# A change to a kernel

A Trainium2 kernel in Tile. Each change is traced through the code before it is run; then its result is given, and at the end why.

## The inputs

From the reference program:

~~~python
D_MODEL = 1024
BATCH = 1
SEQ = 256
DEPTH = 2
HEAD_DIM = 64
NSA_HEADS = 8
NSA_KV_GROUPS = 2
NSA_HPG = NSA_HEADS // NSA_KV_GROUPS
MOBA_HEADS = 8
CMP_STRIDE = 16
CMP_LEN = 2 * CMP_STRIDE
CMP_HIDDEN = 128
SEL_BLOCK = 64
SEL_TOPK = 16
WINDOW = 512
MOBA_BLOCK = 256
MOBA_TOPK = 3
Q_CHUNK = 128
ROPE_THETA = 10000.0
D_FF = -(-8 * D_MODEL // (3 * 256)) * 256
NEG = -1e30
FORCE_SCORE = 1e4
NSA_QW = NSA_HEADS * HEAD_DIM
NSA_KVW = NSA_KV_GROUPS * HEAD_DIM
NSA_GATEW = NSA_HEADS * 3
MOBA_W = MOBA_HEADS * HEAD_DIM
BRANCH_GATEW = 2 * D_MODEL
IN_SPLITS = (NSA_QW, NSA_KVW, NSA_KVW, NSA_KVW, NSA_KVW, NSA_KVW, NSA_KVW, NSA_GATEW, MOBA_W, MOBA_W, MOBA_W, BRANCH_GATEW)
IN_COLS = NSA_QW + 6 * NSA_KVW + NSA_GATEW + 3 * MOBA_W + BRANCH_GATEW
kernel_name = "nsa_moba_gated_hybrid_trunk"
_drawn_inputs = setup_inputs
def setup_inputs(seed: int = 0) -> dict:
    key = jax.random.key(seed)
    ks = jax.random.split(key, 24)
    def nrm(k, shape, s):
        return jax.random.normal(k, shape, jnp.float32) * s
    L, D, DH = DEPTH, D_MODEL, HEAD_DIM
    positions = (jnp.arange(SEQ, dtype=jnp.int32)[None, :] +
                 jax.random.randint(ks[2], (BATCH, 1), 0, 1024, dtype=jnp.int32)).astype(jnp.int32)
    return {
        "x": nrm(ks[0], (BATCH, SEQ, D), 1.0),
        "c": nrm(ks[1], (BATCH, D), 1.0),
        "positions": positions,
        "w_ada": nrm(ks[3], (L, D, 6 * D), 0.5 * D ** -0.5),
        "b_ada": nrm(ks[4], (L, 6 * D), 0.02),
        "norm_mix": 1.0 + nrm(ks[5], (L, D), 0.02),
        "norm_ffn": 1.0 + nrm(ks[6], (L, D), 0.02),
        "w_in": nrm(ks[7], (L, D, IN_COLS), D ** -0.5),
        "nsa_q_gain": 1.0 + nrm(ks[8], (L, DH), 0.02),
        "nsa_k_gain": 1.0 + nrm(ks[9], (L, DH), 0.02),
        "nsa_cmp_pe": nrm(ks[10], (L, CMP_LEN, DH), 0.1),
        "nsa_cmp_k_w1": nrm(ks[11], (L, CMP_LEN * DH, CMP_HIDDEN), (CMP_LEN * DH) ** -0.5),
        "nsa_cmp_k_w2": nrm(ks[12], (L, CMP_HIDDEN, DH), CMP_HIDDEN ** -0.5),
        "nsa_cmp_v_w1": nrm(ks[13], (L, CMP_LEN * DH, CMP_HIDDEN), (CMP_LEN * DH) ** -0.5),
        "nsa_cmp_v_w2": nrm(ks[14], (L, CMP_HIDDEN, DH), CMP_HIDDEN ** -0.5),
        "moba_q_gain": 1.0 + nrm(ks[15], (L, DH), 0.02),
        "moba_k_gain": 1.0 + nrm(ks[16], (L, DH), 0.02),
        "w_up_nsa": nrm(ks[17], (L, NSA_QW, D), NSA_QW ** -0.5),
        "w_up_moba": nrm(ks[18], (L, MOBA_W, D), MOBA_W ** -0.5),
        "w_out": nrm(ks[19], (L, D, D), D ** -0.5),
        "w_ffn_in": nrm(ks[20], (L, D, 2 * D_FF), D ** -0.5),
        "w_ffn_out": nrm(ks[21], (L, D_FF, D), D_FF ** -0.5),
    }
def setup_inputs(seed=0):
    import zlib
    import numpy as np
    out = dict(_drawn_inputs(seed))
    spreads = {}
    factors = {'norm_mix': 8.0,
     'norm_ffn': 6.443,
     'nsa_q_gain': 8.0,
     'nsa_k_gain': 8.0,
     'nsa_cmp_pe': 8.0,
     'moba_q_gain': 8.0,
     'moba_k_gain': 8.0}
    for name, (base, spread) in spreads.items():
        noise = np.random.default_rng([zlib.crc32(name.encode()), seed]).standard_normal(out[name].shape)
        drawn = base * np.exp(spread * noise) if base else spread * noise
        out[name] = __import__('jax').numpy.asarray(drawn.astype(out[name].dtype))
    for name, factor in factors.items():
        out[name] = (out[name] * factor).astype(out[name].dtype)
    return out
~~~

## The kernel

This version passes the check below. Parts that the changes do not touch are left out, as marked.

~~~python
import random
from collections import deque
import concourse.bass as bass
import concourse.tile as tile
from concourse import mybir
from concourse.masks import make_identity
F32 = mybir.dt.float32
F32R = mybir.dt.float32r
BF16 = mybir.dt.bfloat16
I32 = mybir.dt.int32
AF = mybir.ActivationFunctionType
ALU = mybir.AluOpType
AX = mybir.AxisListType
PSUM = bass.MemoryType.PSUM
P = 128
NEG = -1e30
EPS = 1e-6
# ... lines 18 to 43 left out
        self.kind, self.view, self.slot, self.name, self.dt = kind, view, kind.slots[0], name, dt
# ... lines 45 to 56 left out
        self.before, self.ops = {}, []
class Ref:
    def __init__(self, val, fn, part=None):
        self.val, self.fn, self.part = val, fn, part
# ... lines 61 to 67 left out
    def rearrange(self, *s, **k):
        return self._do(lambda a: a.rearrange(*s, **k))
    def bitcast(self, dt):
        return self._do(lambda a: a.bitcast(dt))
    def to_broadcast(self, s):
        return self._do(lambda a: a.to_broadcast(s))
    def of(self, part):
        return self if part is None else Ref(self.val, self.fn, (self.part or ()) + (part,))
def AP(x):
    return x.ap() if isinstance(x, Ref) else x
# ... lines 78 to 82 left out
class Op:
    def __init__(self, no, alts, key):
# ... lines 85 to 89 left out
        self.func, self.loads, self.forms, self.paced, self.then, self.loose = None, None, None, False, None, False
# ... lines 91 to 93 left out
OVER = {"PE": 0.0, "DVE": 0.08, "ACT": 0.1, "POOL": 0.0, "SP": 0.0, "Q": 0.0}
LAT = {"PE": 0.24, "DVE": 0.09, "ACT": 0.09, "POOL": 0.2, "SP": 0.0, "Q": 0.0}
TABLES = ((AF.Exp, AF.Tanh), (AF.Sin,), (AF.Silu, AF.Sin, AF.Tanh), (AF.Ln,))
SETS = {"exp_and_others": (AF.Exp, AF.Tanh), "silu_and_others": (AF.Silu, AF.Sin, AF.Tanh),
        "natural_log_exp_and_others": (AF.Ln, AF.Exp)}
SIZE = {F32: 4, F32R: 4, BF16: 2, I32: 4}
class Program:
# ... lines 101 to 106 left out
    FLAT, STICK = (P, P), 20.0
    filler, zeros = None, None
    BIAS = {"DVE": 0.8, "POOL": 0.5}
# ... lines 110 to 112 left out
    def slots(self, kind, aps, cells=None, psum=False):
        self.kinds[kind] = Kind([Slot(a, cells[i] if cells else [Cell()]) for i, a in enumerate(aps)], psum)
    def val(self, kind, view=lambda a: a, dt=None, spare=False):
        k = self.kinds[kind]
        v = Val(k, view, kind, dt)
        v.spare = spare
        k.queue.append(v)
        self.allvals.append(v)
        return Ref(v, lambda a: a)
# ... lines 122 to 207 left out
    def order(self):
# ... lines 209 to 216 left out
        for v in self.allvals:
            if v.ops:
                v.left, v.end, v.placed = v.ops, 0.0, False
                v.kind.queue.append(v)
# ... lines 221 to 226 left out
        dma = 0.0
        ready = [op for op in self.ops if not npred[op.no]]
        out = []
        eps = {"PE": 0.08, "DVE": 0.05, "ACT": 0.05, "POOL": 0.05, "SP": 0.0, "Q": 0.0}
# ... lines 231 to 234 left out
        def place(op):
            t = 0.0
            picks = []
            for v in op.acc:
                if not v.placed and v not in op.new:
                    parked.setdefault(id(v), []).append(op)
                    aside.add(op)
# ... lines 242 to 245 left out
            for v in op.new:
                k = v.kind
                i = taken.get(id(k), 0)
                taken[id(k)] = i + 1
                if k.queue[i] is not v:
                    if i == 0:
                        parked.setdefault(id(v), []).append(op)
                        aside.add(op)
# ... lines 254 to 273 left out
        while left:
# ... lines 275 to 280 left out
            for op in ready:
                if "SP" in op.alts and not op.loose and op.no != loads[0] and (
                        op.paced or self.ops[loads[0]].stage == "lead"):
# ... lines 284 to 328 left out
            for v, s in zip(op.new, picks):
                v.kind.queue.popleft()
                v.slot, v.placed = s, True
                ready += parked.pop(id(v), ())
                if v.kind.queue:
                    ready += parked.pop(id(v.kind.queue[0]), ())
# ... lines 335 to 351 left out
            if op.bytes:
                free[e] = t + c
                if e == "SP":
                    rate, rest = (412e3, 1.75) if op.stage == "lead" else (self.RATE, self.REST)
                    dma = max(dma, t + c + 0.1) + op.bytes / rate
                    end = dma + rest
# ... lines 358 to 370 left out
            if e == "SP":
                issued.add(op.no)
# ... lines 373 to 384 left out
    def fill(self, t0, t1):
# ... lines 386 to 388 left out
        t0 = max(t0, self.ended[z.first.no] + LAT["DVE"])
# ... lines 390 to 396 left out
        op = Op(-1, {"PE": (n * cost, [lambda: self.nc.tensor.matmul(
            bank.rearrange("p (a b) -> p a b", b=P), AP(zs), AP(zs)[:, None, :].to_broadcast([P, 4, P]),
# ... lines 399 to 417 left out
    def replay(self, steps, seed):
        rng = random.Random(seed)
        free = dict.fromkeys(LAT, 0.7)
        start, end, by = [], [], []
        dma, table, form, gaps = 0.0, (), self.FLAT, []
        for i, (e, op, c, deps) in enumerate(steps):
# ... lines 424 to 445 left out
            by.append(who)
            free[e] = t + c - OVER[e]
            if e == "SP":
# ... lines 449 to 453 left out
                dma = max(dma, t + c + 0.1) + op.bytes / 412e3 + pause
                end.append(dma + 1.9)
# ... lines 456 to 458 left out
        for gap, i in gaps:
            n = 0
            while i >= 0 and n < 14:
                no = steps[i][1].no
                to[no] = max(to.get(no, 0.0), min(gap, 3.0))
                j, n = by[i], n + 1
# ... lines 465 to 491 left out
class Engines:
# ... lines 493 to 495 left out
    def raw(self, eng, cost, fn, reads, writes):
        self.p.op({eng: (cost, [fn])}, reads, writes)
    @staticmethod
    def _psum(*rs):
        return any(isinstance(r, Ref) and r.val.kind.psum for r in rs)
    def _vec(self, engs, n, two, fn, reads, writes, psum=False, extra=0.0):
        alts = {}
        for e in engs:
            if e == "DVE":
                per = n if (two or psum) else n / 2
                alts[e] = (0.155 + per / 960 + extra, [lambda: fn(self.nc.vector)])
            else:
                alts[e] = (0.5 + n * (2.7e-3 if two else 2.0e-3) + extra, [lambda: fn(self.nc.gpsimd)])
        self.p.op(alts, reads, writes)
    def tt(self, out, a, b, op, engs=("DVE",), late=(), extra=0.0):
        self._vec(engs, cols(out), True, lambda v: v.tensor_tensor(AP(out), AP(a), AP(b), op=op),
                  [a, b, *late], [out], extra=extra)
    def stt(self, out, a, s, b, op0, op1, accum=None):
        kw = {} if accum is None else {"accum_out": accum}
        n = cols(out)
        self._vec(("DVE",), n, True,
                  lambda v: v.scalar_tensor_tensor(AP(out), AP(a), AP(s), AP(b), op0=op0, op1=op1,
                                                   **{k: AP(x) for k, x in kw.items()}),
                  [a, s, b], [out] + list(kw.values()))
    def ttr(self, out, a, b, op0, op1, init, accum, scale=1.0):
        self._vec(("DVE",), cols(out), True,
                  lambda v: v.tensor_tensor_reduce(AP(out), AP(a), AP(b), AP(scale), AP(init), op0, op1, AP(accum)),
                  [a, b, init, scale], [out, accum])
    def ts(self, out, a, s1, s2, op0, op1=None, engs=("DVE",)):
        kw = {} if op1 is None else {"op1": op1}
        self._vec(engs, cols(out), False,
                  lambda v: v.tensor_scalar(AP(out), AP(a), AP(s1), AP(s2), op0=op0, **kw),
                  [a, s1, s2], [out], psum=self._psum(a),
                  extra=0.12 if self._psum(a) and isinstance(s1, Ref) else 0.0)
    def copy(self, out, a, engs=("DVE",)):
        self._vec(engs, cols(out), False, lambda v: v.tensor_copy(AP(out), AP(a)), [a], [out], psum=self._psum(a))
    def reduce(self, out, a, op, negate=False):
        kw = {"negate": True} if negate else {}
        self._vec(("DVE",), cols(a), True, lambda v: v.tensor_reduce(AP(out), AP(a), op=op, axis=AX.X, **kw),
                  [a], [out])
    def recip(self, out, a):
        self._vec(("DVE",), cols(out), True, lambda v: v.reciprocal(AP(out), AP(a)), [a], [out])
    def act(self, out, a, func, scale=None, bias=None, accum=None, late=()):
        kw, reads = {}, [a]
        c = (0.17 if self._psum(a) else 0.215) + cols(out) / 1200
        if scale is not None:
            kw["scale"] = scale
            reads.append(scale)
            c += 0.08 if isinstance(scale, Ref) else 0.0
        if bias is not None:
            kw["bias"] = bias
            reads.append(bias)
            c += 0.08
        writes = [out]
        if accum is not None:
            kw["accum_out"] = accum
            writes.append(accum)
            c += 0.1
        op = self.p.op({"ACT": (c, [lambda: self.nc.scalar.activation(AP(out), AP(a), func,
                                                                      **{k: AP(x) for k, x in kw.items()})])},
                       reads + list(late), writes)
        if any(func in x for x in TABLES):
            op.func = func
            if self.table is not None and func in self.table.loads:
                op.preds[self.table.no] = self.table
            self.funcs.append(op)
# ... lines 562 to 568 left out
    def evac(self, out, a):
        n = cols(out)
        self.p.op({"ACT": (0.17 + n / 1200, [lambda: self.nc.scalar.activation(AP(out), AP(a), AF.Copy)]),
                   "DVE": (0.155 + n / 960, [lambda: self.nc.vector.tensor_copy(AP(out), AP(a))])}, [a], [out])
    def mm(self, out, lhsT, rhs, start, stop, cost=None):
        if cost is None:
            n = cols(rhs)
            full = str(AP(lhsT).dtype) == str(F32)
            cost = (4 * n / 2400 + 0.006) if full else n / 2400 + 0.0135
        op = self.p.op({"PE": (cost, [lambda: self.nc.tensor.matmul(AP(out), AP(lhsT), AP(rhs), start=start,
                                                                    stop=stop)])}, [lhsT, rhs], [out])
        self.formed(op, AP(lhsT).shape[0], AP(out).shape[0])
# ... lines 581 to 584 left out
    def term(self, out, lhsT, rhs, first):
# ... lines 586 to 590 left out
        def go():
            v.gone += 1
            self.nc.tensor.matmul(AP(out), AP(lhsT), AP(rhs), start=first, stop=v.gone == v.terms)
        n = cols(rhs)
        full = str(AP(lhsT).dtype) == str(F32)
        cost = (4 * n / 2400 + 0.006) if full else n / 2400 + 0.0135
        self.formed(self.p.op({"PE": (cost, [go])}, [lhsT, rhs], [out], term=s), P, P)
    def tr(self, out, a, ident):
        op = self.p.op({"PE": (0.109, [lambda: self.nc.tensor.transpose(AP(out), AP(a), AP(ident))])}, [a, ident], [out])
        self.formed(op, AP(a).shape[0], P)
    def dma(self, out, src, q="SP", least=60000):
        o = AP(out)
        n = SIZE[o.dtype]
        for d in o.shape:
            n *= d
        n = max(n, least)
        eng = {"SP": self.nc.sync, "ACT": self.nc.scalar}[q]
        return self.p.op({q: (0.43 if q == "SP" else 0.15, [lambda: eng.dma_start(AP(out), AP(src))])},
                         [src], [out], nbytes=n)
# ... lines 610 to 623 left out
def trunk_kernel(tc, pools, A):
    nc = tc.nc
    cp, ps, dr = pools
    L = A["w_in"].shape[0]
    D = A["x"].shape[-1]
    S = A["x"].shape[-2]
    DH = 64
    NT = S // P
    KD = D // P
    DFF = A["w_ffn_out"].shape[1]
    KF = DFF // P
    x_in = A["x"].rearrange("b s d -> (b s) d")
    out = A["out"].rearrange("b s d -> (b s) d")
    R = Program(nc)
    E_ = Engines(R)
    tt, stt, ttr, ts, act, evac, mm, tr, dma = (E_.tt, E_.stt, E_.ttr, E_.ts, E_.act, E_.evac, E_.mm, E_.tr, E_.dma)
    def tiles(kind, n, shape, dt=F32):
        R.slots(kind, [cp.tile(list(shape), dt, name=f"{kind}{i}", tag=f"{kind}{i}") for i in range(n)])
    def const(name, shape, dt=F32):
        tiles(name, 1, shape, dt)
        return R.val(name)
    banks = [ps.tile([P, 512], F32, name=f"bank{i}", tag=f"bank{i}") for i in range(8)]
    bc = [[Cell()] for _ in range(8)]
    R.filler = [(c[0], b) for c, b in zip(bc, banks)]
    for kind, ids in (("acc", (0, 1, 2)), ("s", (3, 4)), ("y", (5,)), ("t", (6, 7)), ("n", (0, 1, 2, 3, 4, 5))):
        R.slots(kind, [banks[i] for i in ids], [bc[i] for i in ids], psum=True)
# ... lines 650 to 652 left out
    def arena(kind, ids, spare=(), inturn=False):
        def fresh(i):
            return lambda dt: cp.tile([P, 2048], dt, name=f"{kind}{i}", tag=f"big{i}")
        R.kinds[kind] = Kind([Slot(first, [big[i]], fresh(i), i in spare) for i in ids], inturn=inturn)
    arena("raw", (0, 1, 2, 11), (11,))
    arena("lraw", (0, 1, 2, 17))
    arena("hi", (3, 4, 5, 15, 12), (15, 12))
    arena("lo", (6, 7, 8, 16, 13), (16, 13))
    arena("hp", (9, 10))
    arena("hd", (11,))
# ... lines 663 to 668 stand in the diff
    tiles("aw", 3, [P, 1024])
    tiles("gbc", 1, [P, 1024])
    tiles("grow", 1, [8, P])
    R.slots("gd", [dr.tile([8, P], F32, name="gd0", tag="gd0")])
    tiles("tmp", 6, [P, 512])
    tiles("at", 3, [P, 512])
# ... lines 675 to 677 left out
    tiles("w2", 2, [P, DH])
# ... lines 679 to 682 left out
        if tag not in R.kinds:
            tiles(tag, bufs, [P, n])
        return R.val(tag)
    def v3(t, b):
        return t.rearrange("p (a b) -> p a b", b=b)
    ident = const("ident", [P, P])
# ... lines 689 to 695 stand in the diff
    vecs = const("vecs", [P, NV + 35])
    rows = const("rows", [P, 256 * L])
    posi = vecs.of("pos")[:, NV:NV + 3].bitcast(I32)
    inv = vecs.of("inv")[:, NV + 3:NV + 35]
    gvec = [rows.of("g")[:, 256 * l:256 * (l + 1)] for l in range(L)]
    normT = vecs.of("norm")[:, :2 * L * KD].rearrange("p (a l k) -> p a l k", a=2, l=L)
    bT = vecs.of("b")[:, 2 * L * KD:8 * L * KD].rearrange("p (l s k) -> p l s k", l=L, s=6)
    peT = vecs.of("pe")[:, 8 * L * KD:NV].rearrange("p (l j) -> p l j", l=L)
    sincos = const("sincos", [P, 2, 3, 32])
    nsin = const("nsin", [P, 3, 2, 32])
    maskf = const("maskf", [P, 2 * P])
    zb = R.zeros = const("zb", [P, P], BF16)
    maskc = const("maskc", [P, NT, 256], BF16)
    rowv = const("rowv", [P, 1])
    hk = const("hk", [P, 64])
    hv = const("hv", [P, 128])
    kbd_tok = const("kbd_tok", [64, 128])
    vbd = [const(f"vbd{u}", [P, 128]) for u in range(2)]
    kbd = const("kbd", [P, 64])
    def pool_memset(v, val, eng="POOL"):
        e = {"POOL": nc.gpsimd, "DVE": nc.vector}[eng]
        E_.raw(eng, 0.2, lambda: e.memset(AP(v), val), [], [v])
    ada, mods = {}, {}
    def ada_tiles(l):
        if l not in ada:
            r, mod = {}, {}
            for nm, kind in (("m", 0), ("f", 3)):
                v = const(f"mod_{nm}{l}", [P, 2, KD])
                mod[kind] = v
                r["sh_" + nm] = v[:, 0]
# ... lines 726 to 734 stand in the diff
            b, nv = bT[:, :, kind], normT[:, a]
            stt(b, b, 1.0, nv, ALU.add, ALU.mult)
            ts(b, b, 2.0, None, ALU.mult)
# ... lines 738 to 744 stand in the diff
            if nm in ("m", "f"):
                kind = {"m": 0, "f": 3}[nm]
                for k in range(KD):
# ... lines 748 to 753 stand in the diff
            kind = {"g_m": 2, "g_f": 5}[nm]
            gcol = small(KD, "gcol", 2)
# ... lines 756 to 761 stand in the diff
    ada_due = [0.0]
    def modulation(l, nm):
        while nm + "_done" not in ada.get(l, {}):
            next(ada_it)
        return ada[l]["A_" + nm], ada[l]["sh_" + nm]
    def gate(l, nm):
        while nm + "_col" not in ada.get(l, {}):
            next(ada_it)
        gcol = ada[l][nm + "_col"]
        row, gd, bt = R.val("grow"), R.val("gd"), R.val("t")
        was, R.boost = R.boost, 300.0
        tr(bt[:KD, :P], gcol, ident)
        evac(row, bt[:KD, :P])
        dma(gd, row, least=0).loose = True
        g = ada[l][nm] = R.val("gbc")
        dma(g, gd.rearrange("k p -> (k p)")[None, :].to_broadcast([P, D]), least=0).loose = True
        R.boost = was
# ... lines 779 to 786 left out
    def split_unit(raw, kt, n, spare=False):
# ... lines 788 to 790 left out
        raw = raw[:, :w]
        with R.ahead():
            act(hi, raw, AF.Copy)
            tt(lo, raw, hi.bitcast(F32), ALU.subtract)
# ... lines 795 to 798 left out
    def load_unit(src, kt, n, whole=False, spare=False):
        raw = R.val("raw", spare=spare)
        if len(src.shape) == 3:
            for j in range(2):
                dma(raw.of(j)[:, :kt * n].rearrange("p (k j n) -> p k j n", k=kt, j=2)[:, :, j],
                    src[:, j].rearrange("(k p) n -> p k n", p=P))
        else:
            dma(raw[:, :kt * n].rearrange("p (k n) -> p k n", k=kt), src.rearrange("(k p) n -> p k n", p=P))
        ada_pace(PACE[0])
        if whole:
            u = Unit()
            u.whole, u.kt, u.n = raw[:, :kt * n].rearrange("p (k n) -> p k n", k=kt), kt, n
            return u
        return split_unit(raw, kt, n, spare)
    def mm3(o, xs, wh, wl, first):
        xh, xl = xs[:2]
        E_.term(o, xh, wh, first)
        E_.term(o, xh, wl, False)
        E_.term(o, xl, wh, False)
    def part(o, xs, u, k0, first):
        for k in range(u.kt):
            if u.whole is not None:
                E_.term(o[:, :u.n], xs[k0 + k][2], u.whole[:, k], first and k == 0)
                continue
            mm3(o[:, :u.n], xs[k0 + k], u.hi[:, k], u.lo[:, k], first and k == 0)
    def split_into(hi, lo, src, scale=None):
        if scale is None:
            act(hi, src, AF.Copy)
            tt(lo, src, hi.bitcast(F32), ALU.subtract)
        else:
            act(hi, src, AF.Copy, scale=scale)
            stt(lo, src, scale, hi.bitcast(F32), ALU.mult, ALU.subtract)
        return [(hi[:, j * P:(j + 1) * P], lo[:, j * P:(j + 1) * P]) for j in range(4)]
    def quarter(v, i, *path):
# ... lines 833 to 843 stand in the diff
        s2 = small(2, "ssx2")
        b, r = small(1, "ssx"), small(1, "rx")
        for i in range(2):
            xi, si, xo = x[t].of(i)[:, i * 512:(i + 1) * 512], s2.of(i)[:, i:i + 1], xr[i]
            R.op({"ACT": (0.84, [(lambda o, a, b: lambda: nc.scalar.activation(AP(o), AP(a), AF.Square, accum_out=AP(b)))
                                 (xo, xi, si)]),
                  "DVE": (0.77, [(lambda o, a, b: lambda: nc.vector.scalar_tensor_tensor(
                      AP(o), AP(a), 1.0, AP(a), op0=ALU.mult, op1=ALU.mult, accum_out=AP(b)))(xo, xi, si)])},
                 [xi], [xo, si])
            if i == 0:
                ts(b, si, 1.0 / D, EPS, ALU.mult, ALU.add)
        s1 = s2.of(1)[:, 1:2]
        if log:
            act(r, s1, AF.Ln, scale=1.0 / D, bias=b)
            act(r, r, AF.Exp, scale=-0.5)
        else:
            ts(r, s1, 1.0 / D, b, ALU.mult, ALU.add)
            E_.raw("POOL", 0.75, lambda: nc.gpsimd.tensor_tensor(AP(r), AP(r), AP(mhalf), op=ALU.pow), [r, mhalf], [r])
        return xr, r
    def table_soon(name):
        R.boost = 1000.0
        E_.preload(name)
        R.boost = 0.0
    def h_norm(t, log=True):
        xr, r = h_rstd(t, log)
        for i in range(2):
            xi, xo = x[t].of(i)[:, i * 512:(i + 1) * 512], xr[i]
            R.op({"ACT": (0.72, [(lambda o, a: lambda: nc.scalar.activation(AP(o), AP(a), AF.Copy, scale=AP(r)))(xo, xi)]),
                  "DVE": (0.45, [(lambda o, a: lambda: nc.vector.tensor_scalar(AP(o), AP(a), AP(r), None, op0=ALU.mult))
# ... lines 873 to 886 left out
    def h_chain_(t, Am, SHm):
        R.stage = R.stage[:1] + "h"
# ... lines 889 to 891 left out
        for half in range(2):
# ... lines 893 to 896 left out
            if half == 0 and t == 0:
                for k in range(4):
# ... lines 899 to 901 left out
                    act(u, i, AF.Identity, scale=Am[:, k:k + 1], bias=SHm[:, k:k + 1])
                    ts(d, i, Am[:, k:k + 1], SHm[:, k:k + 1], ALU.mult, ALU.add)
                    tt(v, d, u.bitcast(F32), ALU.subtract)
                    res.append((u, v))
                continue
            for k in range(4):
                kk = half * 4 + k
                o, i = h.of(k)[:, k * P:(k + 1) * P], b[:, k * P:(k + 1) * P]
                if half:
                    act(o, i, AF.Identity, scale=Am[:, kk:kk + 1], bias=SHm[:, kk:kk + 1])
                else:
                    ts(o, i, Am[:, kk:kk + 1], SHm[:, kk:kk + 1], ALU.mult, ALU.add)
# ... lines 914 to 916 left out
    for t in range(3):
        tiles(f"ct{t}", 1, [P, 4 if t < 2 else 1, DH])
        tiles(f"st{t}", 1, [P, 4 if t < 2 else 1, DH])
    def rope_tables(l, gt, late=()):
        G = gt.rearrange("p (a d) -> p a d", d=DH)
        for t in range(3):
# ... lines 923 to 928 left out
            tt(ct[:np_].rearrange("p a (h d) -> p (a h) d", h=2), g8,
               sincos[:np_, 0, t, None, :].to_broadcast([np_, 2 * na, 32]), ALU.mult, engs=("POOL",), late=late)
            tt(st[:np_].rearrange("p a (h d) -> p a h d", h=2), gs,
               nsin[:np_, t, None, :, :].to_broadcast([np_, na, 2, 32]), ALU.mult, engs=("POOL",), late=late)
            CT[t], ST[t] = ct, st
    def rope(src, nh, ci, t, rows=P):
        s3 = src.rearrange("p (h d) -> p h d", d=DH)
        s4 = src.rearrange("p (h two d) -> p h two d", two=2, d=32)
        n = nh * DH
        a, b = temp(n)[:rows], temp(n)[:rows]
        ctb = CT[t][:rows, ci, None, :].to_broadcast([rows, nh, DH])
        stb = ST[t][:rows, ci, None, :].rearrange("p o (two d) -> p o two d", two=2).to_broadcast([rows, nh, 2, 32])
        tt(a.rearrange("p (h d) -> p h d", d=DH), s3, ctb, ALU.mult)
        tt(b.rearrange("p (h two d) -> p h two d", two=2, d=32), s4[:, :, ::-1, :], stb, ALU.mult)
        return a, b
    def sumsq(srcs, n, tag):
# ... lines 945 to 947 left out
        for s, n_ in srcs:
            act(sq.of(o)[:, o:o + n_], s, AF.Square)
            o += n_
        ss = small(n, tag)
        E_.reduce(ss, v3(sq, DH), ALU.add)
        return ss
    def consts():
        pool_memset(zb, 0.0, "DVE")
        E_.raw("POOL", 0.8, lambda: make_identity(nc, AP(ident)), [], [ident])
# ... lines 957 to 963 stand in the diff
        pool_memset(maskf, 0.0)
        for z in (hk, hv, kbd_tok, *vbd):
            pool_memset(z, 0.0)
        E_.raw("POOL", 0.3, lambda: nc.gpsimd.iota(AP(ji), pattern=[[1, P]], base=0, channel_multiplier=-1), [], [ji])
        ts(maskf[:, P:], ji, 0.0, NEG, ALU.is_gt, ALU.mult)
        E_.raw("POOL", 0.6, lambda: nc.gpsimd.iota(AP(jc).rearrange("p (t h n) -> p t h n", t=NT, h=8),
                                                   pattern=[[-P, NT], [0, 8], [16, 32]], base=31,
                                                   channel_multiplier=-1), [], [jc])
        ts(maskc.rearrange("p t n -> p (t n)"), jc, 0.0, NEG, ALU.is_gt, ALU.mult)
        ts(rowv, ji[:, 0:1], -31.0, None, ALU.is_le)
    def angles():
        tiles("posf", 1, [P, 3])
        posf = R.val("posf")
        E_.copy(posf, posi, engs=("POOL",))
        ang, kk, kt = (temp(96) for _ in range(3))
        a3 = ang.rearrange("p (a b) -> p a b", b=32)
        po = ("POOL",)
        tt(a3, posf[:, :, None].to_broadcast([P, 3, 32]), inv[:, None, :].to_broadcast([P, 3, 32]), ALU.mult, engs=po)
        MAGIC = 12582912.0
        ts(kk, ang, 1.0 / TWO_PI, 0.0, ALU.mult, ALU.add, engs=po)
        ts(kk, kk, MAGIC, 0.0, ALU.add, ALU.add, engs=po)
        ts(kk, kk, -MAGIC, 0.0, ALU.add, ALU.add, engs=po)
        for c in (C1, C2, C3, C4):
            ts(kt, kk, -c, 0.0, ALU.mult, ALU.add, engs=po)
            tt(ang, ang, kt, ALU.add, engs=po)
        PIF = 3.1415925
        ts(ang, ang, PIF, -PIF, ALU.min, ALU.max, engs=po)
        act(sincos[:, 1].rearrange("p a b -> p (a b)"), ang, AF.Sin)
        act(ang, ang, AF.Abs)
        ts(ang, ang, -1.0, TWO_PI / 4, ALU.mult, ALU.add, engs=po)
        act(sincos[:, 0].rearrange("p a b -> p (a b)"), ang, AF.Sin)
        ts(nsin[:, :, 0, :], sincos[:, 1], -1.0, 0.0, ALU.mult, ALU.add, engs=po)
        E_.copy(nsin[:, :, 1, :], sincos[:, 1], engs=po)
    COLS = [(512, 512), (1024, 280), (0, 512), (1304, 512)]
    NC0 = 1816
    def lead_in(bs, h, W):
        R.stage = "lead"
        cc = R.val("ccol")
        dma(cc, A["c"])
        for t in range(NT):
            dma(x[t], x_in[t * P:(t + 1) * P])
        adas, raws = {}, {}
        def load(k):
            adas[k] = R.val("sa")
            src = A["w_ada"][0, :2 * D].rearrange("(j k p) c -> p j k c", j=2, p=P)[:, :, k]
            dst = adas[k].rearrange("p (j c) -> p j c", j=2)
            for js in ((slice(0, 1), slice(1, 2)) if k < HALVED else (slice(0, 2),)):
                dma(dst.of(js.start)[:, js] if k < HALVED else dst, src[:, js])
            raws[k] = R.val("lraw", lambda a: a[:, :NC0])
            dma(raws[k], W[k * P:(k + 1) * P, :NC0])
        dma(vecs, A["vecs"], q="ACT")
        table_soon("silu_and_others")
        load(0)
        load(1)
        dma(rows, A["rows"], least=400000)
# ... lines 1019 to 1022 left out
        R.first = True
        cg = R.val("ccol")
        act(cg, cc, AF.Tanh, scale=0.5)
        stt(cg, cg, 1.0, cc, ALU.add, ALU.mult)
        for i in range(2):
            b = R.val("acc")
            with R.burst():
                for k in range(4):
                    tr(b[:, k * P:(k + 1) * P], cg[:, 4 * i + k:4 * i + k + 1].to_broadcast([P, P]), ident)
            act(crow.of(i)[:, i * 512:(i + 1) * 512], b, AF.Copy)
# ... lines 1033 to 1037 left out
                for k in range(2):
                    for t in range(NT):
                        c0 = (q % 2) * 256 + k * P
                        tr(b[:, (k * NT + t) * P:(k * NT + t + 1) * P], xr[t][q // 2][:, c0:c0 + P], ident)
            xT[q] = R.val("pt" if q < 3 else "tmp")
            act(xT[q], b, AF.Copy)
        ada_ready()
# ... lines 1045 to 1050 stand in the diff
        jt = [(3, 0), (3, 1), (0, 0), (1, 0), (0, 1), (1, 1), (2, 0), (2, 1)]
        for j, t in jt:
            bs[(j, t)] = R.val({0: "acc", 1: "acc" if t == 0 else "y", 2: "s", 3: "t"}[j])
        ds, hiv, lov = R.val("hd"), R.val("hp", dt=F32R), R.val("hp", dt=F32R)
        for k in range(KD):
            if k == 2:
                masks()
            R.key = LEAD_KEY * (KD - k)
            for j in range(2):
                ada_dot((adas[k].of(j) if k < HALVED else adas[k])[:, j * D:(j + 1) * D], 0, j, k, mod.of(k)[:, j, k:k + 1])
            with R.ahead():
                d, hi, lo = (a.of(k)[:, k * 256:(k + 1) * 256] for a in (ds, hiv, lov))
                act(d, xT[k // 2][:, (k % 2) * 256:(k % 2 + 1) * 256], AF.Identity,
                    scale=mod.of(k)[:, 1, k:k + 1], bias=mod.of(k)[:, 0, k:k + 1])
                act(hi, d, AF.Copy)
                tt(lo, d, hi.bitcast(F32), ALU.subtract)
# ... lines 1067 to 1070 left out
            if k in WHOLE:
                for j, t in jt:
                    c0, n = COLS[j]
                    E_.term(bs[(j, t)][:, :n], d[:, t * P:(t + 1) * P], raws[k][:, c0:c0 + n], k == 0)
# ... lines 1075 to 1079 left out
    def sublayer_mix(l, h):
        W = A["w_in"][l]
# ... lines 1082 to 1101 left out
        def post_grpA(t, b1, b2):
            R.stage = f"{l}postA"
            kvd = temp()
            act(kvd.rearrange("p (c u d) -> p c u d", u=2, d=DH),
                v3(b1[:, :256], DH)[:, :, None, :].to_broadcast([P, 4, 2, DH]), AF.Copy)
            ss = sumsq([(b1[:, 256:384], 128), (b2[:, 0:128], 128)], 4, "ss4")
            r = rstd_of(ss, 4, 1.0 / DH, EPS, "r4")
            kk = temp(256)
            for br, src in ((0, b1[:, 256:384]), (1, b2[:, 0:128])):
                a, c = rope(src, 2, 1, t)
                tt(kk.of(br)[:, br * 128:(br + 1) * 128], a, c, ALU.add)
            v = R.val("vsw").rearrange("p (b c) -> p b c", b=2)
            act(v.of(0)[:, 0], b1[:, 384:512], AF.Copy)
# ... lines 1115 to 1122 stand in the diff
            gates[t] = g
            bt = trans4(kvd)
            for i in range(2):
                for par in range(2):
                    pr = slice(par * 64, par * 64 + 64)
                    src = bt[pr].rearrange("p (c i j r) -> p c i j r", c=4, i=8, r=2)[:, :, :, :, par]
                    dst = E[i].of((t, par))[pr].rearrange("p (c u) -> p c u", c=4)[:, :, t * 64:(t + 1) * 64] \
                        .rearrange("p c (i j) -> p c i j", j=8)
                    pe = peT[pr, l, None, None, i * 8:(i + 1) * 8].to_broadcast([64, 4, 8, 8])
                    tt(dst, src, pe, ALU.add, extra=0.08)
            tt(v3(kk, DH), v3(kk, DH), r[:, :, None].to_broadcast([P, 4, DH]), ALU.mult)
# ... lines 1134 to 1138 left out
        def post_qa(t, b):
            R.stage = f"{l}post"
            ss = sumsq([(b, 512)], 8, "ss8")
            a, c = rope(b, 8, 0, t)
            rqa[t] = rstd_of(ss, 8, 1.0, DH * EPS, "rqa")
            q = temp()
            tt(q.rearrange("p (c g d) -> p g c d", c=4, g=2), a.rearrange("p (g c d) -> p g c d", g=2, c=4),
               c.rearrange("p (g c d) -> p g c d", g=2, c=4), ALU.add)
            qaT[t] = heads_T(quarter(qv, t, t), q)
        def post_qb(t, b):
            R.stage = f"{l}post"
            ss = sumsq([(b, 512)], 8, "ss8")
            a, c = rope(b, 8, 2, t)
            rqb[t] = rstd_of(ss, 8, 1.0, DH * EPS, "rqb")
            tt(a, a, c, ALU.add)
            qbT[t] = heads_T(quarter(qv, 2 + t, 2 + t), a)
        def post_kb(t, b):
            R.stage = f"{l}post"
            ss = sumsq([(b, 512)], 8, "ss8")
            a, c = rope(b, 8, 3, t)
            r = rstd_of(ss, 8, 1.0 / DH, EPS, "rkb")
            tt(a, a, c, ALU.add)
            tt(v3(a, DH), v3(a, DH), r[:, :, None].to_broadcast([P, 8, DH]), ALU.mult)
# ... lines 1162 to 1171 left out
        def mk_gbr(c):
            if c < 2:
                tgv[c] = R.val("tg")
            def post(t, b):
                g = quarter(tgv[c % 2], c // 2 * 2 + t, c // 2, t)
                with R.ahead():
                    act(g, b, AF.Tanh, scale=0.5)
# ... lines 1179 to 1195 left out
                    if kh == 0:
                        bs[t] = R.val("acc")
                    part(bs[t], h[t], u, 4 * kh, kh == 0)
            for t in range(NT):
                post(t, bs[t])
        def mlp():
# ... lines 1202 to 1209 stand in the diff
                w2.append(w)
            b = R.val("y")
            with R.burst():
                mm(b[:, :P], identb, zb, True, False)
                for i in range(8):
                    for kv in range(2):
# ... lines 1216 to 1218 left out
                            m0 = 32 * kv + jh
                            mm(b[r0:r0 + 31, :P], Ej[:, m0:m0 + 31, i], w1[kv][:, jh * 8 + i], False, i == 7,
                               cost=0.07)
            s = R.val("at")[:, :P]
            act(s, b[:, :P], AF.Copy)
            o = b[:, P:P + 60]
            mm(o, s, sel, True, True)
            hx, h2 = small(60, "hx", 1), small(60, "h2", 1)
            act(hx, o, AF.Copy)
# ... lines 1228 to 1248 stand in the diff
                tt(a[pr], a[pr], c[pr], ALU.add)
                ts(kbd_tok[pr, g * 64:(g + 1) * 64], a[pr], r[pr], None, ALU.mult)
            for u in range(2):
                for g in range(2):
                    pr = slice(u * 64 + g * 32, u * 64 + g * 32 + 32)
                    act(vbd[u][pr, g * 64:(g + 1) * 64], b2[pr, 64:], AF.Copy)
# ... lines 1255 to 1258 left out
        def softmax_T(s, t, nh, rq_small, cols_, gate):
# ... lines 1260 to 1265 left out
            for i in range(nh):
                ttr(p3.of(i)[:, i], S3[:, i], m, ALU.add, ALU.max, -3.0e38, mx.of(i)[:, i:i + 1])
# ... lines 1268 to 1270 left out
            for i in range(nh):
                act(p3.of(i)[:, i], p3.of(i)[:, i], AF.Exp, bias=nb[:, i:i + 1], scale=cols_[i],
                    accum=rs.of(i)[:, i:i + 1])
            ri = small(4, "ri", 6)[:, :nh]
            E_.recip(ri, rs[:, :nh])
            if gate is not None:
                gate(ri)
            rib = ri[:, :, None].to_broadcast([P, nh, nk])
            alts = {"DVE": (0.69, [lambda: nc.vector.tensor_tensor(AP(p3), AP(p3), AP(rib), op=ALU.mult)])}
            alts["ACT"] = (nh * (0.19 + nk / 1200) + 0.1,
                           [(lambda i: lambda: nc.scalar.activation(AP(p3)[:, i], AP(p3)[:, i], AF.Copy,
                                                                    scale=AP(ri)[:, i:i + 1]))(i) for i in range(nh)])
            alts["POOL"] = (nh * (0.46 + nk * 1.0e-3),
                            [(lambda i: lambda: nc.gpsimd.tensor_scalar(AP(p3)[:, i], AP(p3)[:, i], AP(ri)[:, i:i + 1], 0.0,
                                                                        op0=ALU.mult, op1=ALU.add))(i) for i in range(nh)])
# ... lines 1286 to 1292 left out
        def nsa_cmp(t):
# ... lines 1294 to 1303 left out
            tt(sc4, s[:, :256].rearrange("p (c g n) -> p c g n", g=2, n=32),
               rq_pg[:, :, :, None].to_broadcast([P, 4, 2, 32]), ALU.mult)
            nm = small(8, "nmc", 2)
            sc3 = v3(sc, 32)
            E_.reduce(nm, sc3, ALU.max, negate=True)
            tt(sc3, sc3, nm[:, :, None].to_broadcast([P, 8, 32]), ALU.add)
            act(sc, sc, AF.Exp)
            rs = small(8, "rsc", 2)
            E_.reduce(rs, sc3, ALU.add)
            E_.recip(rs, rs)
            gt = gates[t].rearrange("p (g c b) -> p c g b", g=2, b=3)
            rs2 = rs.rearrange("p (c g) -> p c g", g=2)
            tt(rs2, rs2, gt[:, :, :, 0], ALU.mult)
            tt(sc3, sc3, rs[:, :, None].to_broadcast([P, 8, 32]), ALU.mult)
# ... lines 1318 to 1324 left out
        def nsa(t):
# ... lines 1326 to 1335 left out
            for p0 in range(0, 4, npair):
# ... lines 1337 to 1343 left out
                for g in range(2):
                    def rbc(nb, mx):
                        stt(pb(nb), pb(mx), -1.0, rqv[:, g, p0:p0 + npair, None].to_broadcast([P, npair, 2]),
                            ALU.mult, ALU.mult)
                    def gate(ri):
                        tt(pb(ri), pb(ri), gv[:, g, p0:p0 + npair, 1:3], ALU.mult)
                    cols_ = [rq[:, g * 4 + p0 + i // 2:g * 4 + p0 + i // 2 + 1] for i in range(nh)]
                    pts[g] = softmax_T(s[g], t, nh, rbc, cols_, gate)
                if y is None:
                    y = R.val("y")
                    mm(v3(y, P), identb, zb[:, None, :].to_broadcast([P, 4, P]), True, False)
# ... lines 1355 to 1368 left out
        def moba(t):
# ... lines 1370 to 1376 left out
            for p0 in range(0, 4, npair):
# ... lines 1378 to 1384 left out
                for g in range(2):
                    def rbc(nb, mx):
                        stt(nb, mx, -1.0, rqv[:, g, p0:p0 + npair], ALU.mult, ALU.mult)
# ... lines 1388 to 1402 left out
        SP = {"qa": [(kv_, 3), (ev, 2)], "qb": [(ev, 2), (ev, 3)], "kb": [(vv, 2), (vv, 3)]}
# ... lines 1404 to 1416 left out
        else:
            rope_tables(l, gvec[l], [ada[l - 1]["g_f"]])
            R.stage = f"{l}grpA"
            b1, b2 = {}, {}
            us = [(c0, n, bb, kh, win(c0, n, kh, True)) for c0, n, bb in ((512, 512, b1), (1024, 280, b2))
# ... lines 1422 to 1427 left out
            for t in range(NT):
                post_grpA(t, b1[t], b2[t])
            dense(0, 512, spilled(post_qa, SP["qa"]) if "qa" in SPILL[l] else post_qa)
        PACE[0] = ADA_PACE[l][0]
        mlp()
        if l:
            dense(1304, 512, spilled(post_qb, SP["qb"]) if "qb" in SPILL[l] else post_qb)
        dense(1816, 512, spilled(post_kb, SP["kb"]) if "kb" in SPILL[l] else post_kb)
        dense(2328, 512, post_vb)
        for t in range(NT):
# ... lines 1438 to 1443 stand in the diff
            dense(2840 + c * 512, 512, mk_gbr(c))
        mT = [[], []]
        mv = [R.val("mT", dt=F32R) for _ in range(NT)]
        R.stage = f"{l}ups"
        gate(l, "g_m")
        for c in range(2):
            cs_ = slice(c * 512, (c + 1) * 512)
            bs = {}
            for w, ys in (("w_up_nsa", yaT), ("w_up_moba", ybT)):
                u = load_unit(A[w][l][:, cs_], 4, 512, UPS_WHOLE[l])
# ... lines 1454 to 1456 left out
            for t in range(NT):
                m1, m2 = temp(), temp()
                stt(m1, tg[(c, t)], 1.0, bs[("w_up_nsa", t)], ALU.add, ALU.mult)
                stt(m2, tg[(2 + c, t)], 1.0, bs[("w_up_moba", t)], ALU.add, ALU.mult)
                tt(m1, m1, m2, ALU.add)
                mT[t] += split_into(quarter(mv[t], 2 * c, c, 0), quarter(mv[t], 2 * c + 1, c, 1), trans4(m1), 0.5)
        WO = A["w_out"][l]
        R.stage = f"{l}wout"
# ... lines 1465 to 1470 left out
        table_soon("natural_log_exp_and_others")
# ... lines 1472 to 1478 left out
    def resid(l, t, c, b, g, e0=0, e1=512):
        cs_ = slice(c * 512 + e0, c * 512 + e1)
        r = temp(e1 - e0)
        R.boost = HBOOST[t] if l < L - 1 or g is ada[l]["g_m"] else 0.0
        with R.ahead():
            tt(r, b[:, e0:e1], g[:, cs_], ALU.mult)
            xx = x[t].of(c)
            xx = (xx.of(e0) if e1 - e0 < 512 else xx)[:, cs_]
            tt(xx, xx, r, ALU.add)
        R.boost = 0.0
        return xx
    def sublayer_ffn(l, h):
        W = A["w_ffn_in"][l]
        R.stage = f"{l}ffn"
        aT = {t: [] for t in range(NT)}
        av = []
        def post(t, n, bg, bu):
# ... lines 1496 to 1498 left out
            with R.ahead(AHEAD[1]):
                tt(th, th, bu[:, :n], ALU.mult)
# ... lines 1501 to 1507 left out
            with R.ahead(AHEAD[2]):
                act(hi, bt[:, :n], AF.Copy)
                tt(lo, bt[:, :n], hi.bitcast(F32), ALU.subtract)
# ... lines 1511 to 1542 left out
        WO = A["w_ffn_out"][l]
        R.stage = f"{l}fout"
# ... lines 1545 to 1547 left out
        for i in range(nu):
            ada_pace(PACE[0])
            raw = R.val("raw")
            dma(raw.rearrange("p (k n) -> p k n", k=2), WO[i * 256:(i + 1) * 256].rearrange("(k p) n -> p k n", p=P))
            us.append(split_unit(raw, 2, D, l < L - 1 and i >= nu - 4))
# ... lines 1553 to 1565 left out
        R.boost = 0.0
        hn = []
        if l < L - 1:
            table_soon("natural_log_exp_and_others")
        for t in range(NT):
            for c in range(2):
# ... lines 1572 to 1574 left out
                for e0, e1 in parts[(t, c)]:
                    xx = resid(l, t, c, bs[(t, c)], ada[l]["g_f"], e0, e1)
                    dma(out[t * P:(t + 1) * P, c * 512 + e0:c * 512 + e1], xx)
# ... lines 1578 to 1590 left out
def kernel(**inputs):
# ... lines 1592 to 1596 left out
    L, D = inputs["norm_mix"].shape
# ... lines 1598 to 1600 left out
    for nm in "kv":
        w = host[f"nsa_cmp_{nm}_w1"]
        host[f"nsa_cmp_{nm}_w1"] = w.reshape(L, -1, P, w.shape[-1]).transpose(0, 2, 1, 3).reshape(L, P, -1)
# ... lines 1604 to 1616 left out
    host["rows"] = np.repeat(gains.reshape(1, -1), P, axis=0)
    arrays, aps = {}, {}
    for name, a in host.items():
        a = np.ascontiguousarray(a)
        arrays["in_" + name] = a
        aps[name] = nc.dram_tensor("in_" + name, a.shape, mybir.dt.from_np(a.dtype), kind="ExternalInput").ap()
    shape = tuple(inputs["x"].shape)
    aps["out"] = nc.dram_tensor("out_0", shape, F32, kind="ExternalOutput").ap()
# ... lines 1625 to 1630 left out
~~~

## The check

Each version is built for the chip and then run in the instruction-level simulator with its race detector on. The run must end, and the outputs must be finite and agree with the reference within bounds. A version can fail by a data race, a semaphore race, a deadlock, NaN or inf, wrong values, a read of memory that it has not written, or a refusal by the build. The simulator fills memory that was never written with NaN and refuses most reads of bytes that still belong to an earlier tile. Tile gives a tile its slot at its first write; tiles of one tag take their slots in the order in which the code first writes them, while other ready work may be reordered; a deadlock over slots is found when the kernel is built.

## Change 1, to the kernel above

~~~diff
--- before.py
+++ after.py
@@ -663,6 +663,7 @@
     arena("sa", (12, 13, 14, 15, 16))
     for kind in ("e", "kk", "qq", "ve", "tg"):
         arena(kind, (12, 13, 14, 15, 16), inturn=True)
+    arena("mw", (16, 11, 17, 15))
     arena("yy", (17, 11, 12, 13, 14), inturn=True)
     arena("mT", (9, 10))
     arena("aT", (15, 16, 12, 13, 14, 11), inturn=True)
@@ -689,7 +690,7 @@
     identb = const("identb", [P, P], BF16)
     sel = const("sel", [P, 60])
     tiles("ccol", 2, [P, KD])
-    mhalf = const("mhalf", [P, 1])
+    mhalf, eps1, eps64 = (const(n, [P, 1]) for n in ("mhalf", "eps1", "eps64"))
     crow = const("crow", [P, D])
     x = [const(f"x{t}", [P, D]) for t in range(NT)]
     NV = 2 * L * KD + L * 6 * KD + L * 16
@@ -726,9 +727,17 @@
                 r["A_" + nm] = v[:, 1]
             ada[l], mods[l] = r, mod
         return mods[l], ada[l]
+    def ada_sum(w, col):
+        stt(w, w, 0.5, crow, ALU.mult, ALU.mult, accum=col)
+    def ada_mod(l, k0):
+        v = mods[l][k0]
+        stt(v[:, 1], v[:, 1], 2.0, normT[:, k0 // 3, l], ALU.mult, ALU.mult)
+        tt(v, v, bT[:, l, k0:k0 + 2], ALU.add)
     def ada_dot(w, l, kind, k, col):
         by = normT[:, kind // 3, l, k:k + 1] if kind in (1, 4) else 0.5
-        ttr(w, w, crow, ALU.mult, ALU.add, bT[:, l, kind, k:k + 1], col, by)
+        E_._vec(("DVE",), 1024, True, lambda v: v.tensor_tensor_reduce(
+            AP(w), AP(w), AP(crow), AP(by), AP(bT)[:, l, kind, k:k + 1], ALU.mult, ALU.add, AP(col)),
+                [w, crow, by, bT], [w, col], extra=0.06 if kind in (1, 4) else 0.0)
     def ada_ready():
         ts(normT, normT, 0.5, None, ALU.mult)
         for a, kind in enumerate((1, 4)):
@@ -738,7 +747,7 @@
     def ada_rows(l, kind, k, col):
         aw = R.val("aw")
         dma(aw, A["w_ada"][l, kind * D + k * P:kind * D + (k + 1) * P]).paced = True
-        ada_dot(aw, l, kind, k, col)
+        ada_sum(aw, col)
     def ada_all():
         for l, nm in ((0, "g_m"), (0, "f"), (0, "g_f"), (1, "m"), (1, "g_m"), (1, "f"), (1, "g_f")):
             mod, _ = ada_tiles(l)
@@ -748,6 +757,7 @@
                     for j in range(2):
                         ada_rows(l, kind + j, k, mod[kind].of((j, k))[:, j, k:k + 1])
                         if (k, j) == (KD - 1, 1):
+                            ada_mod(l, kind)
                             ada[l][nm + "_done"] = True
                         yield
                 continue
@@ -756,6 +766,7 @@
             for k in range(KD):
                 ada_rows(l, kind, k, gcol.of(k)[:, k:k + 1])
                 if k == KD - 1:
+                    tt(gcol, gcol, bT[:, l, kind], ALU.add)
                     ada[l][nm + "_col"] = gcol
                 yield
     ada_it = ada_all()
@@ -833,11 +844,12 @@
         for p_ in path:
             v = v.of(p_)
         return v[:, i * 512:(i + 1) * 512]
+    def rsqrt(r, ss, mul, add, rows=P):
+        act(r[:rows], ss[:rows], AF.Ln, scale=mul, bias={EPS: eps1, DH * EPS: eps64}[add][:rows])
+        act(r[:rows], r[:rows], AF.Exp, scale=-0.5)
     def rstd_of(ss, n, mul, add, tag):
         r = small(n, tag)
-        ts(r, ss, mul, add, ALU.mult, ALU.add)
-        mh = mhalf.to_broadcast([P, n])
-        E_.raw("POOL", 0.5 + 0.22 * n, lambda: nc.gpsimd.tensor_tensor(AP(r), AP(r), AP(mh), op=ALU.pow), [r, mhalf], [r])
+        rsqrt(r, ss, mul, add)
         return r
     def h_rstd(t, log):
         xr = [temp(), temp()]
@@ -957,7 +969,8 @@
         E_.copy(identb, ident)
         idv = ident.rearrange("p (v j c i) -> p v j c i", v=2, j=2, c=2)[:, :, :, :, :15]
         tt(sel.rearrange("p (v c i) -> p v c i", v=2, c=2), idv[:, :, 0], idv[:, :, 1], ALU.add)
-        pool_memset(mhalf, -0.5, "DVE")
+        for v, c in ((mhalf, -0.5), (eps1, EPS), (eps64, DH * EPS)):
+            pool_memset(v, c, "DVE")
     def masks():
         ji = R.val("at", lambda a: a[:, :P].bitcast(I32))
         jc = R.val("at", lambda a: a.bitcast(I32))
@@ -1045,6 +1058,7 @@
         R.first = False
         R.key = 4.0
         angles()
+        table_soon("natural_log_exp_and_others")
         rope_tables(0, gvec[0])
         R.key = 0.0
         mod = ada_tiles(0)[0][0]
@@ -1115,8 +1129,9 @@
             act(v.of(1)[:, 1], b2[:, 128:256], AF.Copy)
             vsw[t] = v
             g = R.val("gates")
-            act(g, b2[:, 256:280], AF.Tanh, scale=0.5)
-            ts(g, g, 0.5, 0.5, ALU.mult, ALU.add)
+            act(g, b2[:, 256:280], AF.Exp, scale=-1.0)
+            ts(g, g, 1.0, None, ALU.add)
+            E_.recip(g, g)
             if t == 0:
                 g0 = g.rearrange("p (h c) -> p h c", c=3)[:, :, 0]
                 ts(g0, g0, rowv, None, ALU.mult)
@@ -1202,8 +1217,8 @@
             R.stage = f"{l}mlp"
             w1, w2 = [], []
             for nm in "kv":
-                raw = R.val("raw")
-                dma(raw, A[f"nsa_cmp_{nm}_w1"][l])
+                raw = R.val("mw")
+                dma(raw, A[f"nsa_cmp_{nm}_w1"][l]).paced = True
                 w1.append(raw.rearrange("p (j h) -> p j h", h=128))
                 w = R.val("w2")
                 dma(w, A[f"nsa_cmp_{nm}_w2"][l])
@@ -1228,21 +1243,21 @@
             act(h2, o, AF.Square)
             ts(h2, h2, 0.044715, 1.0, ALU.mult, ALU.add)
             tt(h2, h2, hx, ALU.mult)
-            act(h2, h2, AF.Tanh, scale=0.7978845608028654)
-            stt(h2, h2, 1.0, hx, ALU.add, ALU.mult)
+            act(h2, h2, AF.Exp, scale=2 * 0.7978845608028654)
+            ts(h2, h2, 1.0, None, ALU.add)
+            E_.recip(h2, h2)
+            stt(h2, h2, 1.0, hx, ALU.subtract, ALU.mult)
             h4 = h2.rearrange("p (a g i) -> p a g i", a=2, g=2)
-            ts(hk.rearrange("p (g i) -> p g i", g=2)[:, :, :15], h4[:, 0], 0.5, None, ALU.mult)
+            ts(hk.rearrange("p (g i) -> p g i", g=2)[:, :, :15], h4[:, 0], -1.0, None, ALU.mult)
             for u in range(2):
-                ts(hv.rearrange("p (u g i) -> p u g i", u=2, g=2)[:, u, :, :15], h4[:, 1], 0.5, None, ALU.mult)
+                ts(hv.rearrange("p (u g i) -> p u g i", u=2, g=2)[:, u, :, :15], h4[:, 1], -1.0, None, ALU.mult)
             b2 = b[:, 192:320]
             with R.burst():
                 mm(b2[:64, :64], hk, w2[0], True, True)
                 mm(b2[:, 64:], hv, w2[1], True, True)
             sq, ss, r = small(64, "sqc", 1), small(1, "ssc", 1), small(1, "rc", 1)
             act(sq[:64], b2[:64, :64], AF.Square, accum=ss[:64])
-            ts(r[:64], ss[:64], 1.0 / DH, EPS, ALU.mult, ALU.add)
-            E_.raw("POOL", 1.5, lambda: nc.gpsimd.tensor_tensor(AP(r)[:64], AP(r)[:64], AP(mhalf)[:64], op=ALU.pow),
-                   [r, mhalf], [r])
+            rsqrt(r, ss, 1.0 / DH, EPS, 64)
             a, c = rope(b2[:64, :64], 1, 0, 2, rows=64)
             for g in range(2):
                 pr = slice(g * 32, g * 32 + 32)
@@ -1438,6 +1453,7 @@
             nsa(t)
         for t in range(NT):
             moba(t)
+        table_soon("exp_and_others")
         for c in range(4):
             if c == 2:
                 PACE[0] = ADA_PACE[l][1]
~~~

### Trace

1. Hunks in order.
- `arena("mw", (16, 11, 17, 15))`: a kind over four existing big buffers.
- `eps1`, `eps64`: two new [P,1] constants beside `mhalf`.
- `ada_sum`, `ada_mod`: new. `ada_dot` gets a hand-written `_vec`.
- `ada_rows` calls `ada_sum`, `ada_all` calls `ada_mod`, and the gate column adds its bias with `tt`.
- `rsqrt`: Ln then Exp on ACT. `rstd_of` uses it in place of the POOL pow.
- Memsets for the three constants.
- `table_soon("natural_log_exp_and_others")` after `angles()`.
- Gates: Exp, add 1, reciprocal in place of Tanh.
- `mlp`: the w1 loads use "mw" and are paced, GELU is by Exp, and the norm is by `rsqrt`.
- `table_soon("exp_and_others")` before the `mk_gbr` loop.

2. Modulation algebra. `cg` is (tanh(c/2)+1)*c = 2*silu(c), so `crow` holds 2*silu(c). `ada_sum` computes `(w*0.5)*crow` and accumulates it, so col = the true dot product. `ada_ready` halves `normT` and makes b = (b+1)*(norm/2)*2 = (b+1)*norm. `ada_mod` gives v[:,1] = dot*2*(norm/2) = dot*norm, then adds bT, so A = (dot+b+1)*norm. That equals the old result. v[:,0] = dot+b, the shift. The shapes are [P,2,KD] against `bT[:, l, k0:k0+2]`, also [P,2,8]. For k0=3, k0//3=1 picks the ffn norm. `mods[l][k0]` exists, since `mod[kind] = v` fills 0 and 3. Closed on values.

3. Does `ada_mod` see all sixteen columns? It is issued at (k,j)=(7,1), after the last `ada_rows`, and its operand `v` carries no part while the columns carry `.of((j, k))`. `Ref.of` builds paths below the whole, and the lead's part writes to `mod` are later read through part-less references in the same way. The hazard code itself is left out. The `_done` flag is set after `ada_mod`, so `modulation` hands its references out later. The gate column is whole at k=7 for the same reason, and `gcol + bT[:, l, kind]` is [P,8] on both sides.

4. `ada_dot` lambda: `AP(by)` returns a float unchanged or the [P,1] view, and `AP(bT)[:, l, kind, k:k + 1]` is [P,1]. The argument order matches `ttr`: out, a, b, scale, init, op0, op1, accum. Only the declared reads widen, to all of `bT`. Closed.

5. `rsqrt`: `act(r, ss, AF.Ln, scale=mul, bias=eps)` then Exp with scale -0.5 gives (mul*ss+add)^-0.5. The dictionary keys are `EPS` and `DH * EPS`; callers pass exactly those expressions, so the lookup finds equal floats. The biases are [rows,1] fp32 in SBUF, legal as ScalarE pointer operands. They are written in `consts()` by `pool_memset(v, c, "DVE")` and the `bias` is appended to reads. Can Ln meet zero? In `mlp` the columns of `hk` past 15 per group stay 0, so `ss` is 0 there, but the bias 1e-6 makes Ln about -13.8 and r = 1000. The product with a zero row is 0. Finite.

6. Tables. After `angles()` the last Sin is issued, and the next set holds Ln and Exp. The printed ACT functions until the `mk_gbr` loop are Exp, Ln, Square, Copy and Identity; gates and GELU no longer call Tanh. `mk_gbr` still uses Tanh, and `table_soon("exp_and_others")` precedes it; that set also holds Exp for any softmax still pending. The Trainium skill's ScalarE page says that the compiler back end places a load before every activation that needs one, so an imperfect hint costs time. Closed.

7. Arena "mw". Two loads, k and v, take two of big16, big11, big17, big15. `raw` is not narrowed: 2048 columns equal 16*128, the width of `w1`. `fresh` makes a new tile per use with tag `big{i}`, like the other kinds. Both w1 tiles end with the matmul loop in `mlp`. No bytes are added for the arena. Could a queue of "mw" block another kind? `arena("mw", ...)` is neither spare nor in turn; slot choice is in left-out lines. Four candidates serve two values, and no printed operation closes a cycle. `paced` only affects the order of SP loads in `order()`, whose condition is partly printed and skips `loads[0]`.

8. Gates: 1/(1+exp(-x)) is the sigmoid. With h near 8 rms and `w_in` at D^-0.5, x has std about 8, so -x stays near 35 at most and exp stays below 1e16. Finite. `ts(g, g, 1.0, None, ALU.add)` and the in-place reciprocal are ordinary SBUF DVE forms.

9. GELU algebra. Before: 0.5*hx*(1+tanh z), with z = 0.79788*(hx+0.044715*hx^3). Now: e = exp(2z), r = 1/(e+1), (r-1)*hx, then times -1.0. Since tanh z = 1-2r, 0.5*(1+tanh z) = 1-r. The identity is right, and both `hk` and `hv` carry the sign.

10. Range of exp(2z): can it overflow? fp32 exp overflows above 88.7. The input is `h`, a normed row with gain `norm_mix` multiplied by 8.0, times (1+scale) with scale std near 0.3, so h is about 8.3 rms. `w_in` has std D^-0.5, so the raw k and v columns are about 8.3. `kvd` copies `b1[:, :256]` without a norm. `peT` adds about 0.8. `nsa_cmp_k_w1` has std (2048)^-0.5 over 2048 inputs, so `hx` has std about 8.4.

11. Numbers. hx=8: 8+22.9=30.9, 2z=49, exp near 2e21, finite. hx=10: 10+44.7=54.7, 2z=87.3, just finite. hx=11: 11+59.5=70.5, 2z=112.5, which is inf. The threshold is near 10.1, or 1.2 standard deviations, so roughly one in nine of 128*60 entries passes it, in layer 0 already. Tanh saturated at 1 for all of these, so the old code had no such value.

12. What follows the inf? `ts(h2, h2, 1.0, None, ALU.add)` keeps inf, the reciprocal gives 0, (0-1)*hx*-1 = hx, which is the right limit. The output would therefore stay finite and correct if the run continued. The non-finite value is nevertheless written to `h2` by ACT and read by DVE, with no clamp between. Whether the simulator stops at an intermediate inf is not settled by any printed line.

13. Weighing. Modulation, rsqrt, gates and tables close on values; the "mw" arena rests on left-out slot code and shows no cycle. The one definite anomaly is on every schedule: `act(h2, h2, AF.Exp, scale=2 * 0.7978845608028654)` writes inf for these scaled inputs. The forecast is that the run meets a non-finite value on the way in the layer 0 `mlp`, with a pass remaining possible if only the outputs are examined.

Verdict before the run: it produces NaN or inf (chance of passing: 36 in 100).

### Result

The version produced NaN or inf.

~~~text
NonfiniteError: dt.float32@h20_165_set:[[60, 128], [1, 60]]_acted has 931 nonfinite elements, 12.122395833333334%
~~~

## Trying a fix

Steps 10 to 13 already found this fault. The message names `h20` in the `_acted` write, shape [60, 128]: 931 of its 7680 elements are nonfinite, 12.12 %, near the one in nine of step 11. The repair has to bound the argument of the GELU `AF.Exp` from above.

~~~diff
--- before.py
+++ after.py
@@ -1244,4 +1244,5 @@
             ts(h2, h2, 0.044715, 1.0, ALU.mult, ALU.add)
             tt(h2, h2, hx, ALU.mult)
+            ts(h2, h2, 20.0, None, ALU.min)
             act(h2, h2, AF.Exp, scale=2 * 0.7978845608028654)
             ts(h2, h2, 1.0, None, ALU.add)
~~~

With `h2` at most 20, the exponent is at most 31.9 and exp about 7e13, which is finite; its reciprocal near 1e-14 vanishes against 1.0, so saturated entries still give `hx`. Large negative inputs give exp 0 and a result of 0. The gates' exponent stays far below 88. What remains is a value or ordering fault that the early stop hid, or a schedule moved by one more DVE instruction; both look less likely than a pass. Chance of passing: 82 in 100.

The patched version passed the check.

The run confirms that with `ts(h2, h2, 20.0, None, ALU.min)` the whole change passes; no run tested its other hunks alone, and the patched version was not run on a chip. The patch cures the fault for one more DVE instruction in each call of `mlp` and gives up no part of the change. "shape [60, 128]" misreads step and count pairs: the tile is [128, 60]. The gates' Exp still has no bound in code, only one from these inputs.

## Why change 1 failed

A non-finite value that an activation writes on the way fails the check, not only one in the outputs. That is seen in the message, which rejects the activation's own write. In IEEE arithmetic the unpatched lines recover, since 1/inf = 0 gives hx; whether a chip's reciprocal does the same was not run, so harm on a chip is unsettled. The Tanh that protected the earlier kernel saturates at 1.

The trace in hindsight. Steps 10 and 11 decided it: "roughly one in nine" stands against about one in 8.2 in the run. The result settles the doubt of step 12: an inf written by ScalarE is rejected before the reciprocal can absorb it. Steps 3 and 7 rested on left-out hazard and slot code. The pass of the patched version agrees with the conclusion of step 3, though no run isolates it. The example that step 3 gives is not borne out by the printed lead: it writes and reads `mod` under the same part, `mod.of(k)`, and shows no part-less read. Step 4 is wrong that only the declared reads differ: `extra=0.06` also raises the cost estimate of the call for kinds 1 and 4, which leaves its values alone. A deadlock over slots is found at the build, and the failing version already got past it, so the "mw" arena of step 7 closes no cycle there. The trace named no second fault, and the patched version met none.

To carry over. When tanh or a sigmoid is rewritten through exp, bound the exponent with the scaled inputs, any cubic term included, and compare it with the fp32 limit of 88.7; a correct limit after the reciprocal does not keep the intermediate value finite.
